# A change to a kernel

A Trainium2 kernel in raw Bass. Each change is traced through the code before it is run; then its result is given, and at the end why.

## The inputs

From the reference program:

~~~python
D_MODEL = 1024
BATCH = 1
SEQ = 512
DEPTH = 2
CHUNK = 64
Q_BLOCK = 128
EPS = 1e-6
NEG = -1e30
FOX_HEADS = 4
FOX_DIM = 64
DIFF_HEADS = 4
DIFF_QK = 64
DIFF_V = 2 * DIFF_QK
MLA_HEADS = 4
MLA_NOPE = 64
MLA_ROPE = 32
MLA_V = 64
MLA_Q_RANK = 256
MLA_KV_RANK = 128
ROPE_THETA = 10000.0
D_FF = 2816
CONV_W = 3
MIX_WIDTH = FOX_HEADS * FOX_DIM + DIFF_HEADS * DIFF_V + MLA_HEADS * MLA_V
IN_SIZES = (FOX_HEADS * FOX_DIM, FOX_HEADS * FOX_DIM, FOX_HEADS * FOX_DIM, FOX_HEADS,
            DIFF_HEADS * 2 * DIFF_QK, DIFF_HEADS * 2 * DIFF_QK, DIFF_HEADS * DIFF_V,
            MLA_Q_RANK, MLA_KV_RANK, MLA_ROPE)
IN_COLS = sum(IN_SIZES)
GRID_W = 64
CTX_LEN = 256
N_MIXERS = 4
F32 = jnp.float32
ML_HEADS = 4
ML_DK = 256
ML_DV = 512
ML_QK = ML_HEADS * ML_DK
ML_INNER = ML_HEADS * ML_DV
ML_CHUNK = 64
ML_SPLITS = (ML_QK, 2 * ML_QK, 2 * ML_QK + ML_INNER, 2 * ML_QK + 2 * ML_INNER, 2 * ML_QK + 3 * ML_INNER)
ML_PROJ = 2 * ML_QK + 3 * ML_INNER + 4 * ML_HEADS
def setup_inputs(seed=0):
    out = dict(first_inputs(seed))
    for name, value in second_inputs(seed + 1).items():
        if name != "x":
            out[name + "_2"] = value
    return out
def setup_inputs(seed=0):
    import zlib
    import numpy as np
    out = dict(_drawn_inputs(seed))
    spreads = {}
    factors = {'diff_norm_g': 3.795,
     'q_norm_g': 8.0,
     'kv_norm_g': 8.0,
     'ln2_g': 2.869,
     'conv_b': 2.844,
     'final_g': 2.731,
     'ada_b_2': 4.021,
     'norm_g_2': 8.0,
     'ml_head_g_2': 8.0,
     'at_q_g_2': 8.0,
     'at_k_g_2': 8.0,
     'at_sink_2': 8.0}
    for name, (base, spread) in spreads.items():
        noise = np.random.default_rng([zlib.crc32(name.encode()), seed]).standard_normal(out[name].shape)
        drawn = base * np.exp(spread * noise) if base else spread * noise
        out[name] = __import__('jax').numpy.asarray(drawn.astype(out[name].dtype))
    for name, factor in factors.items():
        out[name] = (out[name] * factor).astype(out[name].dtype)
    return out
~~~

## The kernel

This version passes the check below. Parts that the changes do not touch are left out, as marked.

~~~python
from contextlib import ExitStack
import math
import numpy as np
import concourse.bass as bass
from concourse import mybir
F32 = mybir.dt.float32
F32R = mybir.dt.float32r
ALU = mybir.AluOpType
ACT = mybir.ActivationFunctionType
AX_X = mybir.AxisListType.X
P = 128
D = 1024
KT = D // P
T = 512
TC = 256
TA = T + TC
NT = T // P
NA = TA // P
DEPTH = 2
EPS = 1e-6
NEG = -1e30
D_FF = 2816
FT = D_FF // P
FF_CHUNKS = [8, 8, 6]
SLOTS = 5
SPLIT_SLOTS = 3
SLOT = 1024
FQ, FK, FV, FG = 0, 256, 512, 768
DQ, DK, DV = 772, 1284, 1796
CQ, CKV, KR = 2308, 2564, 2692
ML_H, ML_DK, ML_DV = 4, 256, 512
ML_T = 2 * 1024
ML_O, ML_Z, ML_G = ML_T + 2048, ML_T + 4096, ML_T + 6144
AT_H, AT_KV = 16, 4
ROW0 = {0: 0, 1: 32}
def weight_jobs():
    jobs = []
    def add(key, src, layer, k0, kn, cols):
        jobs.append((key, src, layer, k0, kn, cols))
    for l in range(DEPTH):
# ... lines 41 to 49 left out
            add(("wo", l, j), "w_o", l, 0, KT, [(256 * j, 256)])
        for j in range(FT):
            add(("up", l, j), "w_up", l, 0, KT, [(256 * j, 256)])
            if j < 12:
                add(("ada", l, j), "ada_w_2", l, 0, KT, [(256 * j, 256)])
        for j in range(4):
            for c in range(3):
                add(("dn", l, j, c), "w_down", l, sum(FF_CHUNKS[:c]), FF_CHUNKS[c], [(256 * j, 256)])
# ... lines 58 to 66 left out
            add(("oz", j), "ml_w_in_2", 0, 0, KT, [(ML_O + 128 * j, 128), (ML_Z + 128 * j, 128)])
        for j in range(4):
            add(("mo", f, j), "ml_w_out_2", 0, 8 * f, 8, [(256 * j, 256)])
    for j in range(4):
        add(("aq", j), "at_w_in_2", 0, 0, KT, [(256 * j, 256)])
    for j in range(2):
        add(("akv", j), "at_w_in_2", 0, 0, KT, [(1024 + 256 * j, 256)])
    for j in range(4):
        add(("az", j), "at_w_in_2", 0, 0, KT, [(1536 + 256 * j, 256)])
    for j in range(4):
        add(("ao", j), "at_w_out_2", 0, 0, KT, [(256 * j, 256)])
    return jobs
PLAIN = ("ada", "uq", "ukv")
def weight_units(jobs):
    units, of, split = [], {}, 0
    for n, (key, src, layer, k0, kn, cols) in enumerate(jobs):
        w = sum(c for _, c in cols)
        parts = [kn] if kn * w <= SLOT else [kn // 2, kn - kn // 2]
        of[key], k = [], k0
        for kk in parts:
            of[key].append(len(units))
            units.append((n, k, kk, w, None if key[0] in PLAIN else split))
            split += key[0] not in PLAIN
            k += kk
    return units, of
def param_columns():
    at, n = {}, 0
    for name, width in [("eps", 1), ("ln1", 16), ("ln2", 16), ("fin", 8), ("ng", 16), ("qn", 4), ("kvn", 2),
                        ("dn", 2), ("fb", 2), ("conv", DEPTH * 4 * 2 * FT), ("lam", DEPTH * 256), ("adab", 48),
                        ("c", 16), ("gbi", 1), ("gbf", 1), ("hg", 16), ("qg", 64), ("kg", 64), ("sink", 16),
                        ("idn", 128)]:
        at[name] = n
        n += width
    return at, n
PC, NPRM = param_columns()
AL, CM, MM, COS, SIN, TAB1 = 0, 2048, 2560, 3072, 3584, 4096
QK, VT, CN, KRB, MQ, MK, MV = 4096, 10240, 13312, 14848, 15360, 17408, 19456
BF, CB, CUM, LAMT = 20480, 22016, 24064, 24576
GUH, GUL, YB = 0, 11264, 22528
HCH, HCL, XC, HN, MQK, MVT, EF = 0, 2048, 4096, 6144, 12288, 15360, 18444
MMX, EMC, ACOL = 23820, 24588, 24804
NC = 22528
GH, SG = 12288, 18444
ATT, ATQ, KTK, ATK, AQT, ATV, AZ = 4096, 5504, 9600, 12672, 15744, 19840, 21376
AKR, ATMP, APT, AO = 15744, 0, 5504, 7424
TAB3 = 640 + 512 + 256
ARENA = 25680
def e_segments(d, s):
    if d == 0:
        off = sum(TA - P * j for j in range(s))
        return [(P * s, TA, off)]
    if s == 0:
        return [(0, P, 0), (TC, TA, P)]
    if s == 1:
        return [(0, TA, 640)]
    off = 640 + 768 + sum(P * (j - 1) for j in range(2, s))
    return [(TC, TC + P * (s - 1), off)]
def e_block(d, s, t):
    for a, b, off in e_segments(d, s):
        if a <= P * t < b:
            return 2688 * d + off + P * t - a
def e_sources(d, t):
    if d == 0:
        return list(range(t + 1))
    if t < 2:
        return list(range(t, 2))
    return [0, 1] + list(range(t, NA))
def units1():
    return ([("fox", h, 0) for h in range(4)] + [("diff", h, c) for h in range(4) for c in range(2)]
            + [("mla", h, 0) for h in range(4)])
def program(nc, wts, prm, tab1, tab3, xt, ct, out, known):
    counts, names = {}, {}
    def tick(engine, *keys):
        counts[engine] = counts.get(engine, 0) + 1
        for k in keys:
            assert (engine, k) not in names, (engine, k)
            names[(engine, k)] = counts[engine]
        return 1
    def at(engine, *key):
        if known is None:
            return 1
        return known[(engine, key)]
    def now(engine):
        return counts[engine]
    jobs = weight_jobs()
    units_w, units_of = weight_units(jobs)
    split_no = {u: v[4] for u, v in enumerate(units_w) if v[4] is not None}
    unit_of_split = {v: u for u, v in split_no.items()}
    with ExitStack() as ctx:
        base = -(-nc.sbuf_base // 64) * 64
        total = SLOTS * SLOT + 2 * SPLIT_SLOTS * SLOT + 3 * KT * T + 4 * T + NPRM + 3 + 496 + ARENA
        ctx.enter_context(nc.sbuf_tensor("slab", [P, total + 16], F32))
        top = [0]
        def place(name, cols, dtype=F32, off=None):
            if off is None:
                off = top[0]
                top[0] += -(-cols // 8) * 8
                assert top[0] <= total + 16, (name, top[0], total)
            t = nc.alloc_sbuf_tensor_at(name, [P, cols], dtype, offset=base + 4 * off)
            return t, off
        def grid(t, b):
            return t[:].rearrange("p (a b) -> p a b", b=b)
        wring = grid(place("wring", SLOTS * SLOT)[0], SLOT)
        wh_t, wh_off = place("wh", SPLIT_SLOTS * SLOT, F32R)
        wl_t, _ = place("wl", SPLIT_SLOTS * SLOT, F32R)
        wh, wl = grid(wh_t, SLOT), grid(wl_t, SLOT)
# ... lines 173 to 177 left out
        norm_sq = grid(place("norm_sq", 2 * T)[0], T)
# ... lines 179 to 183 left out
        mod = place("mod", 96)[0]
        msc = place("msc", 32)[0]
        csil = place("csil", 16)[0]
# ... lines 187 to 194 left out
        ps = ctx.enter_context(nc.psum_tensor("ps", [P, 8, 512], F32))
        psf = ps[:].rearrange("p b n -> p (b n)")
        pe_done = ctx.enter_context(nc.semaphore("pe_done"))
        act_done = ctx.enter_context(nc.semaphore("act_done"))
        dve_done = ctx.enter_context(nc.semaphore("dve_done"))
        pool_done = ctx.enter_context(nc.semaphore("pool_done"))
        slot_loaded = [ctx.enter_context(nc.semaphore(f"slot_loaded{i}")) for i in range(SLOTS)]
        prm_loaded = ctx.enter_context(nc.semaphore("prm_loaded"))
        x_loaded = ctx.enter_context(nc.semaphore("x_loaded"))
        tab1_loaded = ctx.enter_context(nc.semaphore("tab1_loaded"))
        ctx_loaded = ctx.enter_context(nc.semaphore("ctx_loaded"))
        tab3_loaded = ctx.enter_context(nc.semaphore("tab3_loaded"))
        rope_swapped = ctx.enter_context(nc.semaphore("rope_swapped"))
        out_stored = ctx.enter_context(nc.semaphore("out_stored"))
        def cut(off, *shape):
            n = 1
            for s in shape:
                n *= s
            v = arena[:, off:off + n]
            if len(shape) == 2:
                v = v.rearrange("p (a b) -> p a b", b=shape[1])
            if len(shape) == 3:
                v = v.rearrange("p (a b c) -> p a b c", b=shape[1], c=shape[2])
            return v
        def col(name, i=0, n=1):
            return prmt[:, PC[name] + i:PC[name] + i + n]
        idn = col("idn", 0, P)
        conv = prmt[:, PC["conv"]:PC["conv"] + DEPTH * 8 * FT].rearrange("p (l j m) -> p l j m", l=DEPTH, j=4)
        modv = mod[:].rearrange("p (l m j) -> p l m j", l=DEPTH, j=2)
# ... lines 224 to 237 left out
        aks = st[:, 192:216]
# ... lines 239 to 254 left out
        mqk = cut(MQK, 4, TA)
        mvt = cut(MVT, NA, 514)
        hb = norm_sq
        def scratch(tag):
            if tag[0] == "mC":
                return cut(NC, 2, TC), cut(NC + 2 * TC, TC), cut(NC + 3 * TC, TC)
            return norm_sq, norm_acc, rstd
# ... lines 262 to 270 left out
        atk = cut(ATK, 4, TA)
        aqt = cut(AQT, KT, T)
        atv = cut(ATV, NA, 256)
        az = cut(AZ, KT, T)
        apt = cut(APT, 3, 640)
        akr = cut(AKR, NA, 256)
        ao = cut(AO, 2, D)
        atmp = cut(ATMP, 2, D)
        block = ctx.enter_context(nc.Block())
        norms = {}
        for l in range(DEPTH):
            norms[("ln1", l)] = (xL, KT, T, D)
# ... lines 283 to 291 left out
        before = {t: (order[i - 1] if i else None) for i, t in enumerate(order)}
# ... lines 293 to 295 left out
        def split_norm(tag):
            return tag[0] in ("ln1", "ln2", "mC", "mL")
        def last_scaled(tag):
            return ("hl" if split_norm(tag) else "h", tag, tiles_of[tag] - 1)
        @block.sync
        def _(sp):
            for u, (n, k0, kn, w, split) in enumerate(units_w):
                if u >= SLOTS:
                    if u - SLOTS in split_no:
                        sp.wait_ge(pool_done, at("pool", "lo", u - SLOTS))
                    else:
                        sp.wait_ge(pe_done, at("pe", "used", u - SLOTS))
                if u == 0:
                    sp.dma_start(xL.rearrange("p k t -> p (k t)"), xt).then_inc(x_loaded, 16)
                sp.dma_start(wring[:, u % SLOTS, :kn * w], wts[u, :, :kn * w]).then_inc(slot_loaded[u % SLOTS], 16)
                if u == 3:
                    sp.dma_start(arena[:, 0:TAB1], tab1).then_inc(tab1_loaded, 16)
            sp.wait_ge(out_stored, 16 * KT)
        @block.tensor
        def _(pe):
            sems = {"act": act_done, "dve": dve_done, "pool": pool_done}
            readers = {}
            def claim(banks, *reader):
                for b in banks:
                    if b in readers and readers[b] != reader:
                        pe.wait_ge(sems[readers[b][0]], at(*readers[b]))
                    readers[b] = reader
            def plain(key):
                for u in units_of[key]:
                    n, k0, kn, w, _ = units_w[u]
                    pe.wait_ge(slot_loaded[u % SLOTS], 16 * (u // SLOTS + 1))
                    yield u, k0, wring[:, u % SLOTS, :kn * w].rearrange("p (k w) -> p k w", k=kn)
            def project(key, outs, ready=None, start=True, stop=True, claims=None, between=None):
                us = []
                for u in units_of[key]:
                    n, k0, kn, w, sn = units_w[u]
                    v = [r[:, sn % SPLIT_SLOTS, :kn * w].rearrange("p (k w) -> p k w", k=kn) for r in (wh, wl)]
                    us.append((u, k0, kn, v))
                first, last = us[0][1], us[-1][1] + us[-1][2] - 1
                if len(outs) <= 2:
                    steps = [(o, x) for x in us for o in outs]
                else:
                    steps = [(o, x) for o in outs for x in us]
                if ready:
                    steps = [(o, (u, k0 + i, 1, [r[:, i:i + 1, :] for r in v]))
                             for u, k0, kn, v in us for i in range(kn) for o in outs]
                seen = set()
                for n, (o, (u, k0, kn, v)) in enumerate(steps):
                    if u not in seen:
                        pe.wait_ge(pool_done, at("pool", "lo", u))
                        seen.add(u)
                    if claims and k0 == first:
                        claims(n // len(us))
                    if ready and o is outs[0]:
                        ready(k0)
                    names_ = []
                    if not any(x[1][0] == u for x in steps[n + 1:]):
                        names_.append(("used", u))
                    if k0 + kn - 1 == last:
                        names_ += o[2]
                    for i in range(kn):
                        k = k0 + i
                        for j, (a, b) in enumerate(o[1](k, v[0][:, i, :], v[1][:, i, :])):
                            mm = nc.tensor.matmul(o[0], a, b, start=start and k == first and j == 0,
                                                  stop=stop and k == last and j == 2)
                        if between and i < kn - 1:
                            next(between, None)
                    if names_:
                        mm.then_inc(pe_done, tick("pe", *names_))
            def rows(cols, act_h, act_l):
                return lambda k, h, l: ((h[:, cols], act_h(k)), (h[:, cols], act_l(k)), (l[:, cols], act_h(k)))
            def toks(act_h, act_l):
                return lambda k, h, l: ((act_h(k), h), (act_h(k), l), (act_l(k), h))
            def lat(cols):
                return rows(cols, lambda k: hH[:, k, :], lambda k: hLo[:, k, :])
            def lat_toks(t):
                c = slice(128 * t, 128 * t + 128)
                return toks(lambda k: hH[:, k, c], lambda k: hLo[:, k, c])
            def ctx_toks(t):
                c = slice(128 * t, 128 * t + 128)
                return toks(lambda k: hcH[:, k, c], lambda k: hcL[:, k, c])
            def side(i):
                return slice(128 * i, 128 * i + 128)
            def chain(dst, pairs, *keys, start=True, stop=True):
                for i, (a, b) in enumerate(pairs):
                    last = nc.tensor.matmul(dst, a, b, start=start and i == 0, stop=stop and i == len(pairs) - 1)
                last.then_inc(pe_done, tick("pe", *keys))
            def norm(tag):
                nt, w = norms[tag][1:3]
                if nt > 1:
                    pe.wait_ge(pool_done, at("pool", "acc", tag, nt - 1))
                else:
                    pe.wait_ge(act_done, at("act", "sq", tag, 0))
                claim([7], "act", "ln", tag)
                chain(ps[:, 7, :w], [(ones[:], scratch(tag)[1][:, :w])], ("norm", tag))
            pe.wait_ge(pool_done, at("pool", "ones"))
            pe.wait_ge(prm_loaded, 16)
            def modulation(layer, j):
                w = list(plain(("ada", layer, j)))
                for i in range(2):
                    m = 2 * j + i
                    for k in range(KT):
                        u, k0, wv = w[k // 4]
                        last = nc.tensor.matmul(ps[:, 6, 2 * m:2 * m + 2], wv[:, k - k0, side(i)],
                                                csil[:, 2 * k:2 * k + 2], start=k == 0, stop=k == KT - 1)
                        if k < KT - 1 or i == 0:
                            yield
                last.then_inc(pe_done, tick("pe", *[("used", x[0]) for x in w], ("ada", layer, j)))
            pe.wait_ge(act_done, at("act", "csil"))
            units = units1()
            for l in range(DEPTH):
                norm(("ln1", l))
                def h_ready(k):
                    pe.wait_ge(dve_done, at("dve", "hl", ("ln1", l), k))
                for m in range(2):
                    claim([m], "dve", "cn", l, m)
# ... lines 412 to 508 left out
                def h2_ready(k):
                    pe.wait_ge(dve_done, at("dve", "hl", ("ln2", l), k))
# ... lines 511 to 537 left out
            def both(pair, rows_, cols, *names_):
                return [(ps[0:rows_, 2 * pair, 256:512],
                         rows(cols, lambda k: hcH[:, k, :], lambda k: hcL[:, k, :]), []),
                        (ps[0:rows_, 2 * pair + 1, :], lat(cols), list(names_))]
            def hm_ready(k):
                pe.wait_ge(dve_done, at("dve", "hl", ("mL", 0), k))
            claim([0, 1], "dve", "glf")
            project(("gate",), both(0, 100, slice(0, 100), ("gate",)), hm_ready)
            def project_qk(h):
                for j in range(2):
                    for i in range(2):
                        claim([2 * i, 2 * i + 1], "act", "mqk", h, 2 * j + i)
                    project(("mqk", h, j), both(0, P, side(0), ("mqk", h, 2 * j))
                            + both(1, P, side(1), ("mqk", h, 2 * j + 1)))
# ... lines 552 to 562 left out
            def project_v(key, outs, h, j):
                for t in range(NA):
                    if t < 4:
                        claim([t], "act", "mv2", h, j, t)
                project(key, outs, claims=lambda t: claim([t % 4], "act", "mv2", h, j, t) if t >= 4 else None)
# ... lines 568 to 642 left out
            norm(("mC", 1))
            def ha_ready(k):
                pe.wait_ge(dve_done, at("dve", "hl", ("mL", 1), k))
            for j in range(4):
                for t in range(NT):
                    claim([t], "act", "aq", j, t)
                project(("aq", j), [(ps[:, t, 0:256], lat_toks(t), [("aq", j, t)]) for t in range(NT)],
                        ha_ready if j == 0 else None)
            for m in range(KT):
                pe.wait_ge(dve_done, at("dve", "hl", ("mC", 1), m))
            for j in range(2):
                for t in range(NA):
                    claim([t], "act", "akv", j, t)
                project(("akv", j), [(ps[:, t, 0:256], ctx_toks(t) if t < 2 else lat_toks(t - 2), [("akv", j, t)])
                                     for t in range(NA)])
            for j in range(4):
                for i in range(2):
                    claim([(2 * j + i) % 4], "act", "az", 2 * j + i)
                project(("az", j), [(ps[:, (2 * j + i) % 4, :], lat(side(i)), [("az", 2 * j + i)])
                                    for i in range(2)])
            for t in range(NA):
                pe.wait_ge(dve_done, at("dve", "kr2", t))
                claim([4 + t % 2], "act", "kt", t)
                for g in range(4):
                    last = nc.tensor.transpose(ps[:, 4 + t % 2, 128 * g:128 * g + 128],
                                               ktk[:, t, 128 * g:128 * g + 128], idn)
                last.then_inc(pe_done, tick("pe", ("kt", t)))
            for t in range(NT):
                pe.wait_ge(dve_done, at("dve", "qr2", t))
                for half in range(2):
                    claim([6 + half], "act", "qt", t, half)
                    for j in range(4):
                        last = nc.tensor.transpose(ps[:, 6 + half, 128 * j:128 * j + 128],
                                                   atq[:, t, 512 * half + 128 * j:512 * half + 128 * j + 128], idn)
                    last.then_inc(pe_done, tick("pe", ("qt", t, half)))
            nu = AT_H * NT
            pe.wait_ge(act_done, at("act", "kt", NA - 1))
            pe.wait_ge(act_done, at("act", "qt", NT - 1, 1))
            for s in range(nu + 3 + 6):
# ... lines 682 to 729 left out
        def _(act):
            def split(key, part=slice(None)):
                for u in units_of[key][part]:
                    n, k0, kn, w, sn = units_w[u]
                    act.wait_ge(slot_loaded[u % SLOTS], 16 * (u // SLOTS + 1))
                    if sn >= SPLIT_SLOTS:
                        act.wait_ge(pe_done, at("pe", "used", unit_of_split[sn - SPLIT_SLOTS]))
                    nc.scalar.activation(wh[:, sn % SPLIT_SLOTS, :kn * w], wring[:, u % SLOTS, :kn * w],
                                         ACT.Copy).then_inc(act_done, tick("act", ("hi", u)))
            def square(tag, m, key=None):
                src, nt, w, _ = norms[tag]
                if key:
                    act.wait_ge(dve_done, at("dve", *key, m))
                prev = before[tag]
                if m == 0 and prev:
                    act.wait_ge(pe_done, at("pe", "norm", prev))
                if m in (1, 2) and prev:
                    act.wait_ge(dve_done, at("dve", *last_scaled(prev)))
                if m >= 3:
                    act.wait_ge(pool_done, at("pool", "acc", tag, m - 2))
                sq, acc, _ = scratch(tag)
                dst = acc[:, :w] if m == 0 else sq[:, m % 2, :w]
                nc.scalar.activation(dst, src[:, m, :], ACT.Square).then_inc(act_done, tick("act", ("sq", tag, m)))
            def high(tag, dst, j=0):
                _, nt, w, _ = norms[tag]
                sq = scratch(tag)[0]
                for m in range(nt):
                    act.wait_ge(dve_done, at("dve", "ht", tag, m))
                    if tag[0] in ("mC", "mL"):
                        nc.scalar.activation(dst[:, m, :], sq[:, m % 2, :w], ACT.Identity,
                                             bias=modv[:, tag[1], m, j:j + 1]).then_inc(
                            act_done, tick("act", ("hh", tag, m)))
                    else:
                        nc.scalar.activation(dst[:, m, :], sq[:, m % 2, :w], ACT.Copy).then_inc(
                            act_done, tick("act", ("hh", tag, m)))
# ... lines 765 to 796 left out
                def evacuate_qk(m):
                    act.wait_ge(pe_done, at("pe", "qk", l, m))
                    nc.scalar.activation(qk[:, m, :], ps[:, m % 4, :], ACT.Copy).then_inc(
                        act_done, tick("act", ("qk", l, m)))
# ... lines 801 to 981 left out
            for h in range(ML_H):
# ... lines 983 to 1022 left out
                for j in range(8 * f, 8 * f + 9):
# ... lines 1024 to 1034 left out
                    if j > 8 * f:
                        act.wait_ge(dve_done, at("dve", "gated", j - 1))
                        nc.scalar.activation(g_h[:, j - 1 - 8 * f, :], hn[:, j - 1 - 8 * f, :], ACT.Copy).then_inc(
                            act_done, tick("act", ("gh", j - 1)))
                for j in range(4):
                    split(("mo", f, j + 1) if j < 3 else (("mqk", h + 1, 0) if f == 0 else ("aq", 0)))
                    if f:
                        for m in (2 * j, 2 * j + 1):
                            square(("mC", 1), m, ("xmc", 1))
# ... lines 1044 to 1047 left out
            high(("mC", 1), hcH, 1)
            act.wait_ge(dve_done, at("dve", *last_scaled(("mC", 1))))
            act.dma_start(cut(ATT, TAB3), tab3).then_inc(tab3_loaded, 16)
            for j in range(4):
                split(("aq", j + 1) if j < 3 else ("akv", 0))
                for t in range(NT):
                    act.wait_ge(pe_done, at("pe", "aq", j, t))
                    nc.scalar.activation(atq[:, t, 256 * j:256 * j + 256], ps[:, t, 0:256], ACT.Copy).then_inc(
                        act_done, tick("act", ("aq", j, t)))
            for j in range(2):
                split(("akv", 1) if j == 0 else ("az", 0))
                for t in range(NA):
                    act.wait_ge(pe_done, at("pe", "akv", j, t))
                    dst = akr if j == 0 else atv
                    nc.scalar.activation(dst[:, t, :], ps[:, t, 0:256], ACT.Copy).then_inc(
                        act_done, tick("act", ("akv", j, t)))
            split(("az", 1))
            def evacuate_az(m):
                act.wait_ge(pe_done, at("pe", "az", m))
                nc.scalar.activation(az[:, m, :], ps[:, m % 4, :], ACT.Silu).then_inc(act_done, tick("act", ("az", m)))
            for m in range(4):
                evacuate_az(m)
                if m % 2:
                    split(("az", (m + 3) // 2))
            act.wait_ge(dve_done, at("dve", "kss"))
            nc.scalar.activation(aks, aks, ACT.Ln, bias=col("eps"), scale=1.0 / 64).then_inc(act_done, tick("act"))
            act.wait_ge(act_done, now("act"))
            nc.scalar.activation(aks, aks, ACT.Exp, scale=-0.5).then_inc(act_done, tick("act", ("krs",)))
            for m in range(4, KT):
                evacuate_az(m)
            split(("ao", 0))
            for t in range(NT):
                act.wait_ge(dve_done, at("dve", "qss", t))
                nc.scalar.activation(aqs, aqs, ACT.Ln, bias=col("eps"), scale=1.0 / 64).then_inc(act_done, tick("act"))
                act.wait_ge(act_done, now("act"))
                nc.scalar.activation(aqs, aqs, ACT.Exp, scale=-0.5).then_inc(act_done, tick("act", ("qrs", t)))
            for t in range(NA):
                act.wait_ge(pe_done, at("pe", "kt", t))
                nc.scalar.activation(atk[:, :, 128 * t:128 * t + 128],
                                     ps[:, 4 + t % 2, :].rearrange("p (a b) -> p a b", a=4), ACT.Copy).then_inc(
                    act_done, tick("act", ("kt", t)))
            for t in range(NT):
                for half in range(2):
                    act.wait_ge(pe_done, at("pe", "qt", t, half))
                    nc.scalar.activation(aqt[:, 4 * half:4 * half + 4, 128 * t:128 * t + 128],
                                         ps[:, 6 + half, :].rearrange("p (a b) -> p a b", a=4), ACT.Copy).then_inc(
                        act_done, tick("act", ("qt", t, half)))
            nu = AT_H * NT
# ... lines 1096 to 1131 left out
        def _(dve):
            V = nc.vector
# ... lines 1134 to 1155 left out
            def scaled(tag, gain, dst, x=None):
                src, nt, w, _ = norms[tag]
                dve.wait_ge(act_done, at("act", "rstd", tag))
                for m in range(nt):
                    xs = cn[:, 2, :] if tag[0] == "ckv" else src[:, m, :]
                    ds = cn[:, 2, :] if tag[0] == "ckv" else dst[:, m, :]
                    V.scalar_tensor_tensor(out=ds, in0=xs, scalar=gain(m), in1=rstd[:, :w], op0=ALU.mult,
                                           op1=ALU.mult).then_inc(dve_done, tick("dve", ("h", tag, m)))
            dve.wait_ge(prm_loaded, 16)
            V.tensor_scalar(nsk, col("sink", 0, 16), -1.0, None, ALU.mult).then_inc(dve_done, tick("dve", ("nsk",)))
            def modulation(layer):
                dve.wait_ge(pe_done, at("pe", "ada", layer, 11))
                V.tensor_tensor(modv[:, layer], ps[:, 6, 0:48].rearrange("p (m j) -> p m j", j=2),
                                col("adab", 24 * layer, 24).unsqueeze(2).to_broadcast([P, 24, 2]), ALU.add).then_inc(
                    dve_done, tick("dve", ("mod", layer)))
                dve.wait_ge(dve_done, now("dve"))
                for j in range(2):
                    V.scalar_tensor_tensor(out=mscv[:, layer, j], in0=modv[:, layer, 8:16, j], scalar=1.0,
                                           in1=col("ng", 8 * layer, 8), op0=ALU.add, op1=ALU.mult).then_inc(
                        dve_done, tick("dve", ("msc", layer, j)))
            units = units1()
# ... lines 1177 to 1447 left out
            def head_norm(x, r, gain, heads):
                V.tensor_tensor(x, x, r.unsqueeze(2).to_broadcast([P, heads, 64]), ALU.mult).then_inc(
                    dve_done, tick("dve"))
                dve.wait_ge(dve_done, now("dve"))
                V.tensor_tensor(x, x, gain.unsqueeze(1).to_broadcast([P, heads, 64]), ALU.mult).then_inc(
                    dve_done, tick("dve"))
                dve.wait_ge(dve_done, now("dve"))
# ... lines 1455 to 1464 left out
            for t in range(NT):
                if t:
                    dve.wait_ge(dve_done, at("dve", "qr2", t - 1))
                sq = atmp[:, 0, :]
                V.tensor_tensor(sq, atq[:, t, :], atq[:, t, :], ALU.mult).then_inc(dve_done, tick("dve"))
                dve.wait_ge(dve_done, now("dve"))
                V.reduce_sum(aqs, sq.rearrange("p (h d) -> p h d", h=16), AX_X).then_inc(
# ... lines 1472 to 1537 left out
        def _(pool):
            G = nc.gpsimd
            def split(key):
                for u in units_of[key]:
                    n, k0, kn, w, sn = units_w[u]
                    pool.wait_ge(act_done, at("act", "hi", u))
                    pool.wait_ge(pool_done, now("pool"))
                    G.tensor_tensor(wl[:, sn % SPLIT_SLOTS, :kn * w], wring[:, u % SLOTS, :kn * w],
                                    wh[:, sn % SPLIT_SLOTS, :kn * w].bitcast(F32), ALU.subtract).then_inc(
                        pool_done, tick("pool", ("lo", u)))
            def accumulate(tag, *tiles):
                _, nt, w, _ = norms[tag]
                sq, acc, _ = scratch(tag)
                for m in tiles or range(1, nt):
                    if m == 0:
                        continue
                    pool.wait_ge(act_done, at("act", "sq", tag, m))
                    if counts.get("pool"):
                        pool.wait_ge(pool_done, now("pool"))
                    G.tensor_tensor(acc[:, :w], acc[:, :w], sq[:, m % 2, :w], ALU.add).then_inc(
                        pool_done, tick("pool", ("acc", tag, m)))
# ... lines 1559 to 1646 left out
            def rows_norm(h):
                for t in range(NA):
                    pool.wait_ge(act_done, at("act", "mrs", h, t))
                    pool.wait_ge(pool_done, now("pool"))
                    G.tensor_scalar(hb[:, t % 2, :], hb[:, t % 2, :], mss[:, t % 2:t % 2 + 1], None, ALU.mult
                                    ).then_inc(pool_done, tick("pool", ("hn", h, t)))
            for h in range(ML_H):
# ... lines 1654 to 1672 left out
                for j in range(8 * f, 8 * f + 8):
                    split(("oz", j + 1) if j < 8 * f + 7 else ("mo", f, 0))
                for j in range(4):
                    split(("mo", f, j + 1) if j < 3 else (("mqk", h + 1, 0) if f == 0 else ("aq", 0)))
                    if f:
                        for m in (2 * j, 2 * j + 1):
                            accumulate(("mC", 1), m)
                            accumulate(("mL", 1), m)
            for j in range(1, 4):
                split(("aq", j))
            for j in range(2):
                split(("akv", j))
            for j in range(4):
                split(("az", j))
            split(("ao", 0))
            for i in range(NT):
                for half in range(2):
# ... lines 1690 to 1725 left out
    jobs = weight_jobs()
    units, _ = weight_units(jobs)
    wts = np.zeros((len(units), P, SLOT), np.float32)
    for u, (n, k0, kn, width, _) in enumerate(units):
        key, src, layer, _, _, cols = jobs[n]
# ... lines 1731 to 1738 left out
    def put(name, i, value):
        prm[:value.shape[0], PC[name] + i:PC[name] + i + value.shape[1]] = value
    def columns(v):
        return v.reshape(-1, P).T
    def rows(v):
        return np.broadcast_to(v.reshape(1, -1), (P, v.size))
# ... lines 1745 to 1774 left out
def build(nc, shapes, known):
    t = {n: nc.dram_tensor(n, s, F32, kind="ExternalInput").ap() for n, s in shapes.items()}
    out = nc.dram_tensor("out_t", (P, KT, T), F32, kind="ExternalOutput").ap()
    return program(nc, t["wts"], t["prm"], t["tab1"], t["tab3"], t["xt"], t["ct"], out, known)
# ... lines 1779 to 1782 left out
    wts, prm, xt, ct = layout(a)
# ... lines 1784 to 1793 left out
~~~

## The check

Each version is built for the chip and then run in the instruction-level simulator with its race detector on. The run must end, and the outputs must be finite and agree with the reference within bounds. A version can fail by a data race, a semaphore race, a deadlock, NaN or inf, wrong values, a read of memory that it has not written, or a refusal by the build. The simulator fills memory that was never written with NaN and refuses most reads of bytes that still belong to an earlier tile. The race detector takes semaphore waits and drains, with what follows from them, as order. Queue order serves between TensorE's matmuls and transposes, except in the row-tile case below; on another engine it does not order a compute instruction's write after an earlier compute instruction's read, whatever the distance. It also counts as data races, when nothing orders them, two engines on one PSUM bank and 32-partition quadrant, reads included; two matmuls from different row tiles of one tiling mode into one bank and quadrant; and two Pool instructions in which different Q7 cores both read or both write the same 16 partitions, the cores being counted from each operand's start partition. A wait on an engine's compute instruction covers its earlier compute instructions. Most reads of SBUF or PSUM bytes last written under another tensor's name are refused, padding included.

## Change 1, to the kernel above

~~~diff
--- before.py
+++ after.py
@@ -24,6 +24,7 @@
 FF_CHUNKS = [8, 8, 6]
 SLOTS = 5
 SPLIT_SLOTS = 3
+ADA_SLOTS = 2
 SLOT = 1024
 FQ, FK, FV, FG = 0, 256, 512, 768
 DQ, DK, DV = 772, 1284, 1796
@@ -50,8 +51,8 @@
             add(("wo", l, j), "w_o", l, 0, KT, [(256 * j, 256)])
         for j in range(FT):
             add(("up", l, j), "w_up", l, 0, KT, [(256 * j, 256)])
-            if j < 12:
-                add(("ada", l, j), "ada_w_2", l, 0, KT, [(256 * j, 256)])
+            if 1 <= j <= 12:
+                add(("ada", l, j - 1), "ada_w_2", l, 0, KT, [(256 * j - 256, 256)])
         for j in range(4):
             for c in range(3):
                 add(("dn", l, j, c), "w_down", l, sum(FF_CHUNKS[:c]), FF_CHUNKS[c], [(256 * j, 256)])
@@ -67,11 +68,12 @@
             add(("oz", j), "ml_w_in_2", 0, 0, KT, [(ML_O + 128 * j, 128), (ML_Z + 128 * j, 128)])
         for j in range(4):
             add(("mo", f, j), "ml_w_out_2", 0, 8 * f, 8, [(256 * j, 256)])
-    for j in range(4):
-        add(("aq", j), "at_w_in_2", 0, 0, KT, [(256 * j, 256)])
+    add(("az", 0), "at_w_in_2", 0, 0, KT, [(1536, 256)])
     for j in range(2):
         add(("akv", j), "at_w_in_2", 0, 0, KT, [(1024 + 256 * j, 256)])
     for j in range(4):
+        add(("aq", j), "at_w_in_2", 0, 0, KT, [(256 * j, 256)])
+    for j in range(1, 4):
         add(("az", j), "at_w_in_2", 0, 0, KT, [(1536 + 256 * j, 256)])
     for j in range(4):
         add(("ao", j), "at_w_out_2", 0, 0, KT, [(256 * j, 256)])
@@ -102,7 +104,7 @@
 AL, CM, MM, COS, SIN, TAB1 = 0, 2048, 2560, 3072, 3584, 4096
 QK, VT, CN, KRB, MQ, MK, MV = 4096, 10240, 13312, 14848, 15360, 17408, 19456
 BF, CB, CUM, LAMT = 20480, 22016, 24064, 24576
-GUH, GUL, YB = 0, 11264, 22528
+GUH, GUL, YB, ADAW = 0, 11264, 22528, 24064
 HCH, HCL, XC, HN, MQK, MVT, EF = 0, 2048, 4096, 6144, 12288, 15360, 18444
 MMX, EMC, ACOL = 23820, 24588, 24804
 NC = 22528
@@ -152,6 +154,9 @@
     units_w, units_of = weight_units(jobs)
     split_no = {u: v[4] for u, v in enumerate(units_w) if v[4] is not None}
     unit_of_split = {v: u for u, v in split_no.items()}
+    ada_units = [u for u, v in enumerate(units_w) if jobs[v[0]][0][0] == "ada"]
+    main_units = [u for u in range(len(units_w)) if u not in ada_units]
+    turn = {u: i for us in (ada_units, main_units) for i, u in enumerate(us)}
     with ExitStack() as ctx:
         base = -(-nc.sbuf_base // 64) * 64
         total = SLOTS * SLOT + 2 * SPLIT_SLOTS * SLOT + 3 * KT * T + 4 * T + NPRM + 3 + 496 + ARENA
@@ -198,6 +203,7 @@
         act_done = ctx.enter_context(nc.semaphore("act_done"))
         dve_done = ctx.enter_context(nc.semaphore("dve_done"))
         pool_done = ctx.enter_context(nc.semaphore("pool_done"))
+        ada_loaded = [ctx.enter_context(nc.semaphore(f"ada_loaded{i}")) for i in range(ADA_SLOTS)]
         slot_loaded = [ctx.enter_context(nc.semaphore(f"slot_loaded{i}")) for i in range(SLOTS)]
         prm_loaded = ctx.enter_context(nc.semaphore("prm_loaded"))
         x_loaded = ctx.enter_context(nc.semaphore("x_loaded"))
@@ -276,6 +282,13 @@
         akr = cut(AKR, NA, 256)
         ao = cut(AO, 2, D)
         atmp = cut(ATMP, 2, D)
+        ada_ring = [cut(ADAW, SLOT), norm_sq.rearrange("p a b -> p (a b)")]
+        def raw(u):
+            return ada_ring[turn[u] % ADA_SLOTS] if u in ada_units else wring[:, turn[u] % SLOTS, :]
+        def loaded(u):
+            return ada_loaded[turn[u] % ADA_SLOTS] if u in ada_units else slot_loaded[turn[u] % SLOTS]
+        def loads(u):
+            return 16 * (turn[u] // (ADA_SLOTS if u in ada_units else SLOTS) + 1)
         block = ctx.enter_context(nc.Block())
         norms = {}
         for l in range(DEPTH):
@@ -300,14 +313,21 @@
         @block.sync
         def _(sp):
             for u, (n, k0, kn, w, split) in enumerate(units_w):
-                if u >= SLOTS:
-                    if u - SLOTS in split_no:
-                        sp.wait_ge(pool_done, at("pool", "lo", u - SLOTS))
+                i = turn[u]
+                if u in ada_units:
+                    if i >= ADA_SLOTS:
+                        sp.wait_ge(pe_done, at("pe", "used", ada_units[i - ADA_SLOTS]))
+                    if i % 24 < ADA_SLOTS:
+                        sp.wait_ge(dve_done, at("dve", "hl", ("ln2", i // 24), KT - 1))
+                elif i >= SLOTS:
+                    last = main_units[i - SLOTS]
+                    if last in split_no:
+                        sp.wait_ge(pool_done, at("pool", "lo", last))
                     else:
-                        sp.wait_ge(pe_done, at("pe", "used", u - SLOTS))
+                        sp.wait_ge(pe_done, at("pe", "used", last))
                 if u == 0:
                     sp.dma_start(xL.rearrange("p k t -> p (k t)"), xt).then_inc(x_loaded, 16)
-                sp.dma_start(wring[:, u % SLOTS, :kn * w], wts[u, :, :kn * w]).then_inc(slot_loaded[u % SLOTS], 16)
+                sp.dma_start(raw(u)[:, :kn * w], wts[u, :, :kn * w]).then_inc(loaded(u), 16)
                 if u == 3:
                     sp.dma_start(arena[:, 0:TAB1], tab1).then_inc(tab1_loaded, 16)
             sp.wait_ge(out_stored, 16 * KT)
@@ -323,8 +343,8 @@
             def plain(key):
                 for u in units_of[key]:
                     n, k0, kn, w, _ = units_w[u]
-                    pe.wait_ge(slot_loaded[u % SLOTS], 16 * (u // SLOTS + 1))
-                    yield u, k0, wring[:, u % SLOTS, :kn * w].rearrange("p (k w) -> p k w", k=kn)
+                    pe.wait_ge(loaded(u), loads(u))
+                    yield u, k0, raw(u)[:, :kn * w].rearrange("p (k w) -> p k w", k=kn)
             def project(key, outs, ready=None, start=True, stop=True, claims=None, between=None):
                 us = []
                 for u in units_of[key]:
@@ -355,11 +375,11 @@
                         names_ += o[2]
                     for i in range(kn):
                         k = k0 + i
+                        if between:
+                            next(between, None)
                         for j, (a, b) in enumerate(o[1](k, v[0][:, i, :], v[1][:, i, :])):
                             mm = nc.tensor.matmul(o[0], a, b, start=start and k == first and j == 0,
                                                   stop=stop and k == last and j == 2)
-                        if between and i < kn - 1:
-                            next(between, None)
                     if names_:
                         mm.then_inc(pe_done, tick("pe", *names_))
             def rows(cols, act_h, act_l):
@@ -391,16 +411,16 @@
             pe.wait_ge(pool_done, at("pool", "ones"))
             pe.wait_ge(prm_loaded, 16)
             def modulation(layer, j):
-                w = list(plain(("ada", layer, j)))
-                for i in range(2):
-                    m = 2 * j + i
-                    for k in range(KT):
-                        u, k0, wv = w[k // 4]
-                        last = nc.tensor.matmul(ps[:, 6, 2 * m:2 * m + 2], wv[:, k - k0, side(i)],
-                                                csil[:, 2 * k:2 * k + 2], start=k == 0, stop=k == KT - 1)
-                        if k < KT - 1 or i == 0:
-                            yield
-                last.then_inc(pe_done, tick("pe", *[("used", x[0]) for x in w], ("ada", layer, j)))
+                for u, k0, wv in plain(("ada", layer, j)):
+                    for i in range(2):
+                        m = 24 * (k0 // 4) + 2 * j + i
+                        for k in range(k0, k0 + 4):
+                            last = nc.tensor.matmul(ps[:, 6, 2 * m:2 * m + 2], wv[:, k - k0, side(i)],
+                                                    csil[:, 2 * k:2 * k + 2], start=k == k0, stop=k == k0 + 3)
+                            if (i, k) != (1, k0 + 3):
+                                yield
+                    last.then_inc(pe_done, tick("pe", ("used", u), *([("ada", layer, j)] if k0 else [])))
+                    yield
             pe.wait_ge(act_done, at("act", "csil"))
             units = units1()
             for l in range(DEPTH):
@@ -643,23 +663,24 @@
             norm(("mC", 1))
             def ha_ready(k):
                 pe.wait_ge(dve_done, at("dve", "hl", ("mL", 1), k))
+            def project_az(j):
+                for i in range(2):
+                    claim([(2 * j + i) % 4], "act", "az", 2 * j + i)
+                project(("az", j), [(ps[:, (2 * j + i) % 4, :], lat(side(i)), [("az", 2 * j + i)])
+                                    for i in range(2)], ha_ready if j == 0 else None)
+            project_az(0)
+            for m in range(KT):
+                pe.wait_ge(dve_done, at("dve", "hl", ("mC", 1), m))
+            for j in range(2):
+                for t in range(4):
+                    claim([t], "act", "akv", j, t)
+                project(("akv", j), [(ps[:, t % 4, 0:256], ctx_toks(t) if t < 2 else lat_toks(t - 2),
+                                      [("akv", j, t)]) for t in range(NA)],
+                        claims=lambda t: claim([t % 4], "act", "akv", j, t) if t >= 4 else None)
             for j in range(4):
                 for t in range(NT):
                     claim([t], "act", "aq", j, t)
-                project(("aq", j), [(ps[:, t, 0:256], lat_toks(t), [("aq", j, t)]) for t in range(NT)],
-                        ha_ready if j == 0 else None)
-            for m in range(KT):
-                pe.wait_ge(dve_done, at("dve", "hl", ("mC", 1), m))
-            for j in range(2):
-                for t in range(NA):
-                    claim([t], "act", "akv", j, t)
-                project(("akv", j), [(ps[:, t, 0:256], ctx_toks(t) if t < 2 else lat_toks(t - 2), [("akv", j, t)])
-                                     for t in range(NA)])
-            for j in range(4):
-                for i in range(2):
-                    claim([(2 * j + i) % 4], "act", "az", 2 * j + i)
-                project(("az", j), [(ps[:, (2 * j + i) % 4, :], lat(side(i)), [("az", 2 * j + i)])
-                                    for i in range(2)])
+                project(("aq", j), [(ps[:, t, 0:256], lat_toks(t), [("aq", j, t)]) for t in range(NT)])
             for t in range(NA):
                 pe.wait_ge(dve_done, at("dve", "kr2", t))
                 claim([4 + t % 2], "act", "kt", t)
@@ -667,6 +688,8 @@
                     last = nc.tensor.transpose(ps[:, 4 + t % 2, 128 * g:128 * g + 128],
                                                ktk[:, t, 128 * g:128 * g + 128], idn)
                 last.then_inc(pe_done, tick("pe", ("kt", t)))
+            for j in range(1, 4):
+                project_az(j)
             for t in range(NT):
                 pe.wait_ge(dve_done, at("dve", "qr2", t))
                 for half in range(2):
@@ -731,10 +754,10 @@
             def split(key, part=slice(None)):
                 for u in units_of[key][part]:
                     n, k0, kn, w, sn = units_w[u]
-                    act.wait_ge(slot_loaded[u % SLOTS], 16 * (u // SLOTS + 1))
+                    act.wait_ge(loaded(u), loads(u))
                     if sn >= SPLIT_SLOTS:
                         act.wait_ge(pe_done, at("pe", "used", unit_of_split[sn - SPLIT_SLOTS]))
-                    nc.scalar.activation(wh[:, sn % SPLIT_SLOTS, :kn * w], wring[:, u % SLOTS, :kn * w],
+                    nc.scalar.activation(wh[:, sn % SPLIT_SLOTS, :kn * w], raw(u)[:, :kn * w],
                                          ACT.Copy).then_inc(act_done, tick("act", ("hi", u)))
             def square(tag, m, key=None):
                 src, nt, w, _ = norms[tag]
@@ -1037,7 +1060,7 @@
                         nc.scalar.activation(g_h[:, j - 1 - 8 * f, :], hn[:, j - 1 - 8 * f, :], ACT.Copy).then_inc(
                             act_done, tick("act", ("gh", j - 1)))
                 for j in range(4):
-                    split(("mo", f, j + 1) if j < 3 else (("mqk", h + 1, 0) if f == 0 else ("aq", 0)))
+                    split(("mo", f, j + 1) if j < 3 else (("mqk", h + 1, 0) if f == 0 else ("az", 0)))
                     if f:
                         for m in (2 * j, 2 * j + 1):
                             square(("mC", 1), m, ("xmc", 1))
@@ -1048,44 +1071,48 @@
             high(("mC", 1), hcH, 1)
             act.wait_ge(dve_done, at("dve", *last_scaled(("mC", 1))))
             act.dma_start(cut(ATT, TAB3), tab3).then_inc(tab3_loaded, 16)
+            def evacuate_az(m):
+                act.wait_ge(pe_done, at("pe", "az", m))
+                nc.scalar.activation(az[:, m, :], ps[:, m % 4, :], ACT.Silu).then_inc(act_done, tick("act", ("az", m)))
+            split(("akv", 0))
+            evacuate_az(0)
+            evacuate_az(1)
+            for j in range(2):
+                nxt = ("akv", 1) if j == 0 else ("aq", 0)
+                split(nxt, slice(0, 1))
+                for t in range(NA):
+                    if t == 4:
+                        split(nxt, slice(1, 2))
+                    act.wait_ge(pe_done, at("pe", "akv", j, t))
+                    dst = akr if j == 0 else atv
+                    nc.scalar.activation(dst[:, t, :], ps[:, t % 4, 0:256], ACT.Copy).then_inc(
+                        act_done, tick("act", ("akv", j, t)))
             for j in range(4):
-                split(("aq", j + 1) if j < 3 else ("akv", 0))
+                split(("aq", j + 1) if j < 3 else ("az", 1))
                 for t in range(NT):
                     act.wait_ge(pe_done, at("pe", "aq", j, t))
                     nc.scalar.activation(atq[:, t, 256 * j:256 * j + 256], ps[:, t, 0:256], ACT.Copy).then_inc(
                         act_done, tick("act", ("aq", j, t)))
-            for j in range(2):
-                split(("akv", 1) if j == 0 else ("az", 0))
-                for t in range(NA):
-                    act.wait_ge(pe_done, at("pe", "akv", j, t))
-                    dst = akr if j == 0 else atv
-                    nc.scalar.activation(dst[:, t, :], ps[:, t, 0:256], ACT.Copy).then_inc(
-                        act_done, tick("act", ("akv", j, t)))
-            split(("az", 1))
-            def evacuate_az(m):
-                act.wait_ge(pe_done, at("pe", "az", m))
-                nc.scalar.activation(az[:, m, :], ps[:, m % 4, :], ACT.Silu).then_inc(act_done, tick("act", ("az", m)))
-            for m in range(4):
-                evacuate_az(m)
-                if m % 2:
-                    split(("az", (m + 3) // 2))
-            act.wait_ge(dve_done, at("dve", "kss"))
-            nc.scalar.activation(aks, aks, ACT.Ln, bias=col("eps"), scale=1.0 / 64).then_inc(act_done, tick("act"))
-            act.wait_ge(act_done, now("act"))
-            nc.scalar.activation(aks, aks, ACT.Exp, scale=-0.5).then_inc(act_done, tick("act", ("krs",)))
-            for m in range(4, KT):
-                evacuate_az(m)
-            split(("ao", 0))
+                if j == 0:
+                    act.wait_ge(dve_done, at("dve", "kss"))
+                    nc.scalar.activation(aks, aks, ACT.Ln, bias=col("eps"), scale=1.0 / 64).then_inc(
+                        act_done, tick("act"))
+                    act.wait_ge(act_done, now("act"))
+                    nc.scalar.activation(aks, aks, ACT.Exp, scale=-0.5).then_inc(act_done, tick("act", ("krs",)))
+            for t in range(NA):
+                act.wait_ge(pe_done, at("pe", "kt", t))
+                nc.scalar.activation(atk[:, :, 128 * t:128 * t + 128],
+                                     ps[:, 4 + t % 2, :].rearrange("p (a b) -> p a b", a=4), ACT.Copy).then_inc(
+                    act_done, tick("act", ("kt", t)))
             for t in range(NT):
                 act.wait_ge(dve_done, at("dve", "qss", t))
                 nc.scalar.activation(aqs, aqs, ACT.Ln, bias=col("eps"), scale=1.0 / 64).then_inc(act_done, tick("act"))
                 act.wait_ge(act_done, now("act"))
                 nc.scalar.activation(aqs, aqs, ACT.Exp, scale=-0.5).then_inc(act_done, tick("act", ("qrs", t)))
-            for t in range(NA):
-                act.wait_ge(pe_done, at("pe", "kt", t))
-                nc.scalar.activation(atk[:, :, 128 * t:128 * t + 128],
-                                     ps[:, 4 + t % 2, :].rearrange("p (a b) -> p a b", a=4), ACT.Copy).then_inc(
-                    act_done, tick("act", ("kt", t)))
+                if t < 3:
+                    split(("az", t + 2) if t < 2 else ("ao", 0))
+                    evacuate_az(2 * t + 2)
+                    evacuate_az(2 * t + 3)
             for t in range(NT):
                 for half in range(2):
                     act.wait_ge(pe_done, at("pe", "qt", t, half))
@@ -1167,7 +1194,10 @@
                 dve.wait_ge(pe_done, at("pe", "ada", layer, 11))
                 V.tensor_tensor(modv[:, layer], ps[:, 6, 0:48].rearrange("p (m j) -> p m j", j=2),
                                 col("adab", 24 * layer, 24).unsqueeze(2).to_broadcast([P, 24, 2]), ALU.add).then_inc(
-                    dve_done, tick("dve", ("mod", layer)))
+                    dve_done, tick("dve"))
+                dve.wait_ge(dve_done, now("dve"))
+                V.tensor_tensor(modv[:, layer], ps[:, 6, 48:96].rearrange("p (m j) -> p m j", j=2),
+                                modv[:, layer], ALU.add).then_inc(dve_done, tick("dve", ("mod", layer)))
                 dve.wait_ge(dve_done, now("dve"))
                 for j in range(2):
                     V.scalar_tensor_tensor(out=mscv[:, layer, j], in0=modv[:, layer, 8:16, j], scalar=1.0,
@@ -1542,7 +1572,7 @@
                     n, k0, kn, w, sn = units_w[u]
                     pool.wait_ge(act_done, at("act", "hi", u))
                     pool.wait_ge(pool_done, now("pool"))
-                    G.tensor_tensor(wl[:, sn % SPLIT_SLOTS, :kn * w], wring[:, u % SLOTS, :kn * w],
+                    G.tensor_tensor(wl[:, sn % SPLIT_SLOTS, :kn * w], raw(u)[:, :kn * w],
                                     wh[:, sn % SPLIT_SLOTS, :kn * w].bitcast(F32), ALU.subtract).then_inc(
                         pool_done, tick("pool", ("lo", u)))
             def accumulate(tag, *tiles):
@@ -1673,16 +1703,16 @@
                 for j in range(8 * f, 8 * f + 8):
                     split(("oz", j + 1) if j < 8 * f + 7 else ("mo", f, 0))
                 for j in range(4):
-                    split(("mo", f, j + 1) if j < 3 else (("mqk", h + 1, 0) if f == 0 else ("aq", 0)))
+                    split(("mo", f, j + 1) if j < 3 else (("mqk", h + 1, 0) if f == 0 else ("az", 0)))
                     if f:
                         for m in (2 * j, 2 * j + 1):
                             accumulate(("mC", 1), m)
                             accumulate(("mL", 1), m)
-            for j in range(1, 4):
-                split(("aq", j))
             for j in range(2):
                 split(("akv", j))
             for j in range(4):
+                split(("aq", j))
+            for j in range(1, 4):
                 split(("az", j))
             split(("ao", 0))
             for i in range(NT):
~~~

### Trace

1. The hunks, in order.
   - `ADA_SLOTS = 2`. Job ("ada", l, j-1) now follows ("up", l, j). The last jobs run az0, akv0-1, aq0-3, az1-3, ao. `ADAW` is 24064.
   - `ada_units`, `main_units`, `turn`, `raw`, `loaded` and `loads`: the ada units leave `wring` for a two-slot ring, arena 24064..25088 and `norm_sq`, with semaphores `ada_loaded`.
   - SP waits and destinations follow this. `plain` and both `split`s use the helpers.
   - `project` calls `between` before every k. `modulation` on PE accumulates per half of K, in bank 6 columns 0..47 and 48..95. DVE adds the two halves.
   - PE, ACT and Pool tails are reordered: az0, akv, aq, kt, az1-3, qt. The `krs` activations move to just after the aq 0 evacuation. The kt evacuation moves before the qrs loop.

2. Load rings. An ada job has 8*256 = 2048 columns, so two units of 1024. That gives 24 per layer, and `i % 24 < ADA_SLOTS` picks 0, 1, 24, 25. Unit 0 uses the arena slot and waits for 16; unit 1 uses `norm_sq`; unit 2 returns to slot 0, waits "used" of unit 0 and is awaited at 32. Unit 47 waits for "used" of 45 and is awaited at 16*24 = 384. One DMA per semaphore is in flight, because "used" follows the PE's load wait. This agrees with the Trainium skill's DMA page: one semaphore per in-flight slot, full count awaited. Main unit i likewise waits on unit i-5.

3. Is `norm_sq` free at the first ada load? It has 2*512 = 1024 columns, exactly one slot. The wait is "hl" of ("ln2", l), tile 7. `high` shows ACT reading `sq[:, m % 2, :w]` for these tags; the body of scaled_split is partly left out, but "hl" is by name the last step of the split. The next norm's squares on that buffer should take their `key` wait from residual updates after the down projection, later than these PE reads; that call is left out. The arena slot ends at 25088, under 25680. `YB` starts at 22528 and its extent is left out. `CUM` and `LAMT` share bytes with the slot in the earlier phase. No printed line shows a conflict.

4. Could `between` block the PE? A full up project now makes 2 units * 2 outs * 4 = 16 calls; a job is 2 * 8 = 16 yields. Call 8 emits the first "used", call 16 the second and ("ada", layer, j). With `ready`, kn is 1, and the old test made no call, whereas the new one does. If up 0 is given a generator (call left out), PE waits for ada 0, whose load waits for "hl" 7. `high` runs all m without waiting on PE, so there is no cycle visible. SP reaches ada 0 after the up 1 units, which need only the splits of units before up 0.

5. Bank 6: m reaches 24 + 22 + 1 = 47, so columns 94..96, inside 512. `start` clears bits and not data, by the Trainium skill's PSUM page, and each four-matmul group closes before the next opens. Neither DVE add has more than one PSUM input; a self-wait sits between them, and ("mod", layer) is on the second. These are legal and ordered.

6. Split order at the tail. ACT: az0, akv0, akv1, aq0..aq3, az1, az2, az3, ao0. Pool and PE agree with it. Number az0 as s, s+1. ACT's akv1 second half (s+5) waits used s+2, emitted at t=5 of akv0; PE reaches it after claims on banks 0 and 1 met by evacuations t=0 and t=1, which ACT does before its `t == 4`. aq1 (s+8, s+9) needs s+5 and s+6, the latter at t=3 of aq0, without claims inside. az2 (s+16, s+17) needs s+14, in az1. There is no cycle here.

7. Early az evacuations: tiles 0 and 1 fill 21376..22400, below `NC` = 22528, and follow the last mC scaling on ACT. Tile 2 starts at 22400 and comes much later. No overlap remains.

8. Does any consumer lean on the old ACT order? Before, ACT emitted all aq evacuations, then akv, then az 0..3, then "krs". A DVE wait on act_done for akv or krs therefore covered every write of `atq`. Now akv precedes aq, and "krs" is ticked inside `if j == 0`, after columns 0..255 of `atq` only. Columns 256..1023 are written by aq 1, 2 and 3, later.

9. The reader is the DVE loop: `for t in range(NT): if t: dve.wait_ge(dve_done, at("dve", "qr2", t - 1))`, then `V.tensor_tensor(sq, atq[:, t, :], atq[:, t, :], ALU.mult)`. At t = 0 the loop contains no wait on ACT before this read, yet it reads all 1024 columns. At t = 1 the wait is DVE's own; qr2 0 needs qrs 0, which ACT emits after all aq, so t >= 1 is covered, if qr2 uses qrs 0. Only the first trip is open.

10. Can something else close t = 0? An earlier DVE wait on "krs" or "akv" stands in the left-out lines before this loop. Neither name now reaches aq 3. An explicit wait for aq after krs would close it; the ten lines between `head_norm` and this loop are left out and the old order did not need one. An aq 3 wait before "kss" would instead deadlock, since ACT waits "kss" before evacuating aq 1. PE's kt comes after aq, but the printed lines give DVE no wait on it.

11. Other moves: kt evacuation before qrs needs only kr2, and kr2 needs krs, already issued. `aqt` overlays `akr`, but is written after qr2, past the DVE's akr reads. These close.

12. Ranking. The helpers, ring and PSUM change hold on the printed lines. The open place is `atq` at t = 0: ACT writes aq 1-3 and DVE reads with no printed wait between them. On the printed lines the forecast is a data race on `atq`; the remaining doubt is an unseen explicit aq wait.

Verdict before the run: it fails with a data race (chance of passing: 40 in 100).

### Result

The version failed with a data race.

~~~text
RaceCondition: Single-core race (core 0)
READ(arena_65) without proper synchronization with prior op WRITE(arena_65) which is Activation instruction #1351, but this READ is only synchronized with Activation instructions through #1348.
Prior Instruction I-19190 : ACT Activation wait:S[pe_done]>=1080 out=[dt.float32@arena_65_set+5760:[[25680, 128], [1, 256]]] in=[dt.float32@ps_set:[[4096, 128], [1, 256]], 0, 1, 0] func=ActivationFunctionType.Copy  update:S[act_done]++1
Current Instruction I-22787 : DVE TensorTensor out=[dt.float32@arena_65_set:[[25680, 128], [1, 1024]]] in=[dt.float32@arena_65_set+5504:[[25680, 128], [1, 1024]], dt.float32@arena_65_set+5504:[[25680, 128], [1, 1024]]] op=AluOpType.mult  update:S[dve_done]++1
~~~

## Trying a fix

Steps 8 to 10 found it. ACT #1351 is ("aq", 1, 0): offset 5760 is ATQ 5504 plus 256. DVE's square reads 1024 columns from 5504, synchronized only through #1348, the "krs" Exp. The repair waits for ("aq", 3, t), which covers the earlier column groups.

~~~diff
--- before.py
+++ after.py
@@ -1496,4 +1496,5 @@
                 if t:
                     dve.wait_ge(dve_done, at("dve", "qr2", t - 1))
+                dve.wait_ge(act_done, at("act", "aq", 3, t))
                 sq = atmp[:, 0, :]
                 V.tensor_tensor(sq, atq[:, t, :], atq[:, t, :], ALU.mult).then_inc(dve_done, tick("dve"))
~~~

The wait puts all four column groups of `atq` tile t before its first DVE read. ACT reaches aq 3 after "kss", which DVE signals before this loop, and PE's aq work needs neither kr2 nor qr2, so no cycle appears. No count or space changes. The remaining risk is a later race in the reordered tail that this one hid, likely in left-out attention lines. Chance of passing: 85 in 100.

The patched version passed the check.

The run confirms that one wait closes the race on `atq`, and that the reordered tail holds in the simulator; the patched version was not run on a chip. It cures the fault. At t = 0 it orders what the data require: DVE's square after the four aq copies of its tile. For t >= 1 it likely repeats cover. Counting back from #1351 over the two aq 2 splits makes #1348 the "krs" Exp. ACT waits for "kss" before it, so "kss" precedes the square that the message orders after #1348. The DVE wait that carries this order stands in left-out lines.

## Why change 1 failed

The rule comes from the check's text: only waits and drains, with what follows from them, order DVE after ACT, and a wait on an engine's compute instruction covers its earlier compute instructions, not later ones. Before the change all aq copies preceded akv and "krs", so a wait on "krs" covered them. The Trainium skill's architecture overview calls unsynchronised access by independent engines a real hazard, so a chip could read stale columns too; how often is not run.

The trace in hindsight. The forecast was right, and by the true cause. Step 9 decided it, with step 8 supplying the lost cover. Recounted and holding: 16*24 = 384 for unit 47, columns 94 and 95 in bank 6, 22400 as the end of az tile 1, and the split order s to s+17.

Step 10 rested on the left-out lines between `head_norm` and the loop; the first result shows that no wait reaching the aq 1 copy stands there. The doubts of step 3 on `norm_sq`, `YB` and the residual order, and of step 4 on the generator given to up 0, are settled for the checker by the patched version, which passed.

To carry over. When an engine's instructions are reordered, list for each moved tick the earlier reads and writes that other engines' waits on it had covered. Check that every reader of those bytes is still ordered after their last write, and every overwriter after their last access, by a wait on that instruction or, if it is compute, on a later compute one of its engine, by a drain, or by what follows from other waits and drains; between TensorE's matmuls and transposes queue order serves, the row-tile case apart.
